# A change to a kernel

A Trainium2 kernel in raw Bass. Each change is traced through the code before it is run; then its result is given, and at the end why.

## The inputs

From the reference program:

~~~python
D_MODEL = 1024
BATCH = 1
SEQ = 1024
DEPTH = 2
CHUNK = 64
Q_BLOCK = 128
HEAD_DIM = 64
ROT_DIM = HEAD_DIM // 4
ROPE_THETA = 500000.0
EPS = 1e-6
N_FOX_HEADS = 8
N_DSA_HEADS = 8
N_IDX_HEADS = 8
IDX_DIM = 64
TOPK_MAX = 256
FOX_W = N_FOX_HEADS * HEAD_DIM
DSA_W = N_DSA_HEADS * HEAD_DIM
EVEN_SIZES = (FOX_W, FOX_W, FOX_W, N_FOX_HEADS,
              DSA_W, HEAD_DIM, HEAD_DIM,
              N_IDX_HEADS * IDX_DIM, IDX_DIM, N_IDX_HEADS)
EVEN_IN = FOX_W * 3 + N_FOX_HEADS + DSA_W + 2 * HEAD_DIM + N_IDX_HEADS * IDX_DIM + IDX_DIM + N_IDX_HEADS
EVEN_MIX = FOX_W + DSA_W
N_SWA_HEADS = 16
N_SWA_KV = 2
WINDOW = 128
WINDOW_CHUNKS = WINDOW // CHUNK
ODD_SIZES = (N_SWA_HEADS * HEAD_DIM, N_SWA_KV * HEAD_DIM, N_SWA_KV * HEAD_DIM)
ODD_IN = N_SWA_HEADS * HEAD_DIM + 2 * N_SWA_KV * HEAD_DIM
ODD_MIX = N_SWA_HEADS * HEAD_DIM
D_FF = 2816
CONV_W = 3
N_EVEN = (DEPTH + 1) // 2
N_ODD = DEPTH // 2
kernel_name = 'hybrid_fox_dsa_swa_convffn'
F32 = jnp.float32
def setup_inputs(seed: int = 0) -> dict:
    key = jax.random.key(seed)
    ks = jax.random.split(key, 16)
    n = jax.random.normal
    x = n(ks[0], (BATCH, SEQ, D_MODEL), F32)
    positions = (jax.random.randint(ks[1], (BATCH, 1), 0, 4096)
                 + jnp.arange(SEQ)[None, :]).astype(jnp.int32)
    norm_gains = 1.0 + 0.05 * n(ks[2], (DEPTH, 4, D_MODEL), F32)
    even_w_in = n(ks[3], (N_EVEN, D_MODEL, EVEN_IN), F32) * D_MODEL ** -0.5
    even_b_forget = 3.0 + 0.5 * n(ks[4], (N_EVEN, N_FOX_HEADS), F32)
    even_w_out = n(ks[5], (N_EVEN, EVEN_MIX, D_MODEL), F32) * EVEN_MIX ** -0.5
    odd_w_qkv = n(ks[6], (N_ODD, D_MODEL, ODD_IN), F32) * D_MODEL ** -0.5
    odd_sinks = 0.5 * n(ks[7], (N_ODD, N_SWA_HEADS), F32)
    odd_w_out = n(ks[8], (N_ODD, ODD_MIX, D_MODEL), F32) * ODD_MIX ** -0.5
    ffn_w_in = n(ks[9], (DEPTH, D_MODEL, 2 * D_FF), F32) * D_MODEL ** -0.5
    ffn_conv_w = n(ks[10], (DEPTH, CONV_W, 2 * D_FF), F32) * CONV_W ** -0.5
    ffn_conv_b = 0.01 * n(ks[11], (DEPTH, 2 * D_FF), F32)
    ffn_w_out = n(ks[12], (DEPTH, D_FF, D_MODEL), F32) * D_FF ** -0.5
    return {'x': x, 'positions': positions, 'norm_gains': norm_gains,
            'even_w_in': even_w_in, 'even_b_forget': even_b_forget, 'even_w_out': even_w_out,
            'odd_w_qkv': odd_w_qkv, 'odd_sinks': odd_sinks, 'odd_w_out': odd_w_out,
            'ffn_w_in': ffn_w_in, 'ffn_conv_w': ffn_conv_w, 'ffn_conv_b': ffn_conv_b,
            'ffn_w_out': ffn_w_out}
def setup_inputs(seed=0):
    import zlib
    import numpy as np
    out = dict(_drawn_inputs(seed))
    spreads = {}
    factors = {'odd_sinks': 8.0, 'ffn_conv_b': 4.343}
    for name, (base, spread) in spreads.items():
        noise = np.random.default_rng([zlib.crc32(name.encode()), seed]).standard_normal(out[name].shape)
        drawn = base * np.exp(spread * noise) if base else spread * noise
        out[name] = __import__('jax').numpy.asarray(drawn.astype(out[name].dtype))
    for name, factor in factors.items():
        out[name] = (out[name] * factor).astype(out[name].dtype)
    return out
~~~

## The kernel

This version passes the check below. Parts that the changes do not touch are left out, as marked.

~~~python
from contextlib import ExitStack
from itertools import accumulate
import numpy as np
import concourse.bass as bass
from concourse import mybir
F32 = mybir.dt.float32
F32R = mybir.dt.float32r
BF16 = mybir.dt.bfloat16
I32 = mybir.dt.int32
U32 = mybir.dt.uint32
ALU = mybir.AluOpType
ACT = mybir.ActivationFunctionType
AX = mybir.AxisListType
P = 128
T = 1024
D = 1024
KT = D // P
TB = T // P
HALF = 512
# ... lines 20 to 34 left out
K_FREQ, K_EPS, K_ONE, K_NROW, K_BIT, K_END = 768, 769, 770, 771, 780, 812
# ... lines 36 to 68 left out
    def sem(self, name):
        Stage.used.append(self.nc.alloc_semaphore(f"{self.name}_{name}"))
        return Stage.used[-1]
# ... lines 72 to 82 left out
def three_passes(pe, outs, w_hi, w_lo, x_hi, x_lo, first, last, onto=False):
# ... lines 84 to 99 left out
def swap_halves(sp, dst, src, landed):
    for base in (0, HD):
        for r in range(2):
            to, of = base + ROT // 2 * r, base + ROT // 2 * (1 - r)
            sp.dma_start(dst[to:to + ROT // 2, :], src[of:of + ROT // 2, :]).then_inc(landed, 16)
# ... lines 105 to 156 left out
def setup_stage(nc, block, g, x, positions, norm_gains, conv_w, conv_b, b_forget, consts, gain, act, fw):
    with Stage(nc, "setup") as st:
# ... lines 159 to 169 left out
        const_in, x_in, small_in, pos_in = st.sem("const_in"), [st.sem(f"x_in{b}") for b in range(TB)], st.sem("small_in"), st.sem("pos_in")
        gain_in = st.sem("gain_in")
# ... lines 172 to 177 left out
        def _(sp):
            xv = x[0].rearrange("(b p) d -> p b d", p=P)
            for b in range(TB):
                sp.dma_start(xin[:, b, :], xv[:, b, :]).then_inc(x_in[b], 16)
# ... lines 182 to 202 left out
        def _(sc):
            sc.dma_start(grow[:], gain.partition_broadcast(P)).then_inc(gain_in, 16)
# ... lines 205 to 211 left out
            def root(b):
                sc.wait_ge(x_in[b], 16)
                if b:
                    sc.wait_ge(sq_done, b)
                sc.activation(junk[:], xin[:, b, :], ACT.Square, accum_out=ss[:, b:b + 1]).then_inc(sq_done, 1)
                sc.wait_ge(sq_done, b + 1)
                sc.activation(std[:, b:b + 1], ss[:, b:b + 1], ACT.Sqrt, bias=g.const[:, K_EPS:K_EPS + 1],
                              scale=1.0 / D).then_inc(std_done, 1)
# ... lines 220 to 260 left out
        def _(dve):
# ... lines 262 to 266 left out
            def angles():
# ... lines 268 to 275 left out
                c2 = float(np.float32(np.round((two_pi - c1) * 2 ** 21) / 2 ** 21))
                c3 = two_pi - c1 - c2
                src = ang
                for c in (c1, c2, c3):
                    link(dve.scalar_tensor_tensor(out=red[:], in0=kturn[:], scalar=float(-c), in1=src[:],
                                                  op0=ALU.mult, op1=ALU.add))
                    src = red
# ... lines 283 to 291 left out
            dve.wait_ge(gain_in, 16)
# ... lines 293 to 321 left out
def even_front_stage(nc, block, g, fw, act, fqk, dq, fv, kk, dv, iw, isc, packs, select, rounds, pre, heads):
    N_KEY, N_MISC, N_IQ, N_FQK, N_DQ, N_FV = fw.N_KEY, fw.N_MISC, fw.N_IQ, fw.N_FQK, fw.N_DQ, fw.N_FV
    ROPED = [N_KEY] + [N_IQ + i for i in range(4)] + [N_DQ + i for i in range(4)]
# ... lines 325 to 344 left out
    with Stage(nc, "front") as st:
# ... lines 346 to 356 left out
        H = [slice(h * HALF, (h + 1) * HALF) for h in range(2)]
# ... lines 358 to 541 left out
        def _(pe):
# ... lines 543 to 607 left out
            values_lo(0, slice(0, 2)).then_inc(fv_done, 1)
            values_lo(1, slice(0, 4)).then_inc(fv_done, 1)
            for b in range(2, TB):
# ... lines 611 to 613 left out
                values_lo(b, slice(0, 4)).then_inc(fv_done, 1)
        @block.vector
        def _(dve):
# ... lines 617 to 619 left out
            def rope_part(n, part):
                r, dst, turned = ROPED.index(n) + 1, dest(n), turned_buffer(n)
                if part == 0:
                    dve.wait_ge(swapped[(r - 1) % 2], 64 * ((r - 1) // 2 + 1))
                    dve.tensor_tensor(dst, dst, g.cos[:], ALU.mult).then_inc(cos_done, 1)
                elif part == 1:
                    dve.tensor_tensor(turned, turned, g.sin[:], ALU.mult).then_inc(sin_done, 1)
                else:
                    dve.wait_ge(cos_done, r)
                    dve.wait_ge(sin_done, r)
                    dve.tensor_tensor(dst, dst, turned, ALU.add).then_inc(rope_done, 1)
# ... lines 631 to 707 left out
KB = 1024
class OddFront:
    N_KEY, N_Q, N_V, N_ALL = 0, 1, 9, 10
    ROPED = list(range(9))
    COLUMN = [C_OK] + [C_OQ + P * i for i in range(8)] + [C_OV]
    PAIRS, ROWS = 4, 8
# ... lines 714 to 723 left out
        self.x_src, self.x_mid, self.gains, self.ps = x_src, x_mid, gains, ps
        self.x_in, self.x_out, self.gain_in = x_in, x_out, gain_in
        self.sq1, self.iv1, self.sq2, self.iv2 = sq1, iv1, sq2, iv2
        self.mixed, self.summed, self.h_ready = mixed, summed, h_ready
        def at(nm, shape, dt, offset):
            return nc.alloc_sbuf_tensor_at(f"odd_{nm}", shape, dt, offset=offset)
# ... lines 730 to 755 left out
        self.g1, self.g2 = at("g1", [P, D], F32, fm_at), at("g2", [P, D], F32, fm_at + 4 * KB)
# ... lines 757 to 767 left out
        self.S, self.TR = ([ps[i][:, HALF * h:HALF * h + HALF] for h in range(2)] for i in (0, 1))
# ... lines 769 to 821 left out
    def sync(self, sp, load_up):
# ... lines 823 to 847 left out
        sp.dma_start(self.g1[:], self.gains[0].partition_broadcast(P)).then_inc(self.gain_in, 16)
        sp.dma_start(self.g2[:], self.gains[1].partition_broadcast(P)).then_inc(self.gain_in, 16)
        rows = self.x_src.rearrange("(b p) d -> b p d", p=P)
        for b in range(TB):
            if b == 0:
                sp.wait_ge(self.rope_done, len(self.ROPED))
            else:
                sp.wait_ge(self.x_out[(b - 1) % 2], 16 * ((b - 1) // 2 + 1))
                sp.wait_ge(self.h_ready, b)
            sp.dma_start(self.x[:], rows[b]).then_inc(self.x_in[b % 2], 16)
# ... lines 858 to 860 left out
    def scalar(self, sc, split_w):
# ... lines 862 to 921 left out
        def first(b):
# ... lines 923 to 926 left out
            if b >= self.BY_POOL:
                sc.wait_ge(self.sq1, b + 1)
                sc.activation(self.var[0][:, b:b + 1], self.ss[0][:, b:b + 1], ACT.Sqrt, bias=self.g.const[:, K_EPS:K_EPS + 1],
                              scale=1.0 / D).then_inc(self.root1, 1)
        def second(b):
            sc.wait_ge(self.summed, b + 1)
            sc.dma_start(self.x_mid.rearrange("(b p) d -> b p d", p=P)[b], self.x[:]).then_inc(self.x_out[b % 2], 16)
            sc.wait_ge(self.sq1, b + 1)
            sc.activation(self.junk[:], self.x[:], ACT.Square, accum_out=self.ss[1][:, b:b + 1]).then_inc(self.sq2, 1)
            if b >= self.BY_POOL:
                sc.wait_ge(self.sq2, b + 1)
                sc.activation(self.var[1][:, b:b + 1], self.ss[1][:, b:b + 1], ACT.Sqrt, bias=self.g.const[:, K_EPS:K_EPS + 1],
                              scale=1.0 / D).then_inc(self.root2, 1)
# ... lines 940 to 1013 left out
    def tensor(self, pe):
        N_KEY, N_V, N_Q, N_ALL, NG = self.N_KEY, self.N_V, self.N_Q, self.N_ALL, self.NG
        act, ident = self.act, self.g.const[:, K_ID:K_ID + P]
        H = [slice(h * HALF, (h + 1) * HALF) for h in range(2)]
# ... lines 1018 to 1127 left out
    def vector(self, dve, up_lo):
        N_KEY, N_V, N_Q, N_ALL, NG, g = self.N_KEY, self.N_V, self.N_Q, self.N_ALL, self.NG, self.g
        def rope(n):
            i = self.ROPED.index(n)
            r, dst, turned = i + 1, self.dest(n)[:], self.swap[i % 2][:]
            dve.wait_ge(self.swapped[i % 2], 64 * (i // 2 + 1))
            dve.tensor_tensor(dst, dst, g.cos[:], ALU.mult).then_inc(self.cos_done, 1)
# ... lines 1135 to 1137 left out
            dve.tensor_tensor(dst, dst, turned, ALU.add).then_inc(self.rope_done, 1)
# ... lines 1139 to 1189 left out
        def first(b):
            if b == 0:
                dve.wait_ge(self.gain_in, 32)
# ... lines 1193 to 1199 left out
            dve.wait_ge(self.x_in[b % 2], 16 * (b // 2 + 1))
# ... lines 1201 to 1429 left out
        def at(nm, shape, dt, offset):
            return nc.alloc_sbuf_tensor_at(f"pre_{nm}", shape, dt, offset=offset)
# ... lines 1432 to 1438 left out
def causal_stage(nc, block, g, ps, heads, dsa_keys, spare, steps, select, rounds, pre):
    parts = [(n, c, min(x["nk"], c + HALF)) for n, x in enumerate(steps) for c in range(0, x["nk"], HALF)]
    N, NPARTS = len(steps), len(parts)
    first = [next(j for j, p in enumerate(parts) if p[0] == n) for n in range(N)]
    last = [j - 1 for j in first[1:]] + [NPARTS - 1]
    RING, TURNS, AHEAD, EXP_AHEAD, NP, ROWS, GRP = 4, 2, 6, 4, 6, 8, 4
# ... lines 1445 to 1451 left out
    with Stage(nc, "mix") as st:
        banks = [x[:, c:c + HALF] for x in ps for c in (0, HALF)]
        TR, O, S = banks[0:TURNS], banks[TURNS:TURNS + 2], banks[TURNS + 2:TURNS + 2 + RING]
# ... lines 1455 to 1483 left out
        def pack_head_hi(act, h, what):
            x, r, k = heads[h]
            own, other = halves(r)
            if what == "own":
                act.wait_ge(S_ready, last[TB * (h - 1) - 1] + 1)
# ... lines 1489 to 1491 left out
            else:
                act.wait_ge(S_ready, last[TB * (h - 1) - 1] + 1)
# ... lines 1494 to 1528 left out
        def _(sp):
            sp.wait_ge(pre.fv_done, TB)
            for h in range(1, NH):
                if h >= 2:
                    sp.wait_ge(S_taken, last[TB * (h - 1) - 1] + 1)
# ... lines 1534 to 1551 left out
        def _(pe):
            def scores(j):
# ... lines 1554 to 1564 left out
                if j >= RING:
                    pe.wait_ge(S_taken, j - RING + 1)
# ... lines 1567 to 1605 left out
        def _(act):
            def exp(n):
                nk = steps[n]["nk"]
                act.wait_ge(S_taken, last[n] + 1)
                act.activation(prob[:, n % NP, 0:nk], prob[:, n % NP, 0:nk], ACT.Exp,
                               bias=low[:, n % ROWS, last[n] - first[n]:last[n] - first[n] + 1], scale=-1.0).then_inc(exp_done, 1)
# ... lines 1612 to 1634 left out
        def _(dve):
            def bias_max(j):
                n, c, e = parts[j]
                i = j - first[n]
                dve.wait_ge(S_ready, j + 1)
                if n >= NP and i == 0:
                    dve.wait_ge(T_ready, last[n - NP] + 1)
# ... lines 1642 to 1647 left out
                dve.tensor_tensor_reduce(prob[:, n % NP, c:e], S[j % RING][:, 0:e - c], bias(n, c, e), -0.125,
                                         low[:, n % ROWS, i - 1:i] if i else BIG, ALU.add, ALU.min,
                                         low[:, n % ROWS, i:i + 1]).then_inc(S_taken, 1)
            def copy(j):
                n, c, e = parts[j]
# ... lines 1653 to 1656 left out
            def normalise(grp):
                x, r = steps[grp * GRP], grp * GRP % ROWS
                dve.wait_ge(summed, last[grp * GRP + GRP - 1] + 1)
# ... lines 1660 to 1667 left out
            for j in range(NPARTS + AHEAD + BEHIND + 1):
# ... lines 1669 to 1675 left out
                while groups < N // GRP and last[groups * GRP + GRP - 1] + AHEAD + BEHIND <= j:
# ... lines 1677 to 1679 left out
def act_halves(nc, name, offset):
    act = Halves(*([nc.alloc_sbuf_tensor_at(f"{name}_{p}{h}", [P, KT, HALF], F32R, offset=offset + 32 * KB * h + 16 * KB * i)
                    for h in range(2)] for i, p in enumerate(("hi", "lo"))))
    act.offset = offset
    return act
def trunk_stage(nc, g, name, layer, act, w_mix, mix_rows, w_in, w_out, gains, x_src, x_mid, x_dst, onward, ps, odd_mixer=None, ahead=None, heads=None):
    PLAIN = 3
    NT_UP = 2 * PLAIN
    NS = FT - PLAIN
    NP = 7 * NS
    A11, S2, S1, S3, A12, S4, A22 = range(7)
    DT = FT // 2
    NQ = 7 * DT
    P1, P7, P6, P4, P5, P2, P3 = range(7)
    WHOLE = 5
# ... lines 1695 to 1699 left out
    def at(nm, shape, dt, offset):
        t = nc.alloc_sbuf_tensor_at(f"{name}_{nm}", shape, dt, offset=offset)
        size = int(np.prod(shape[1:])) * (2 if dt == BF16 else 4)
        ends[0] = max(ends[0], offset + size)
        return t
    if odd_mixer:
        G, SMALL, RING, Y, RAW = base, base + 90 * KB, base + 90 * KB + 512, base + 114 * KB + 512, base + 122 * KB + 512
        odd_input, act = act, act_halves(nc, "odd_act", base + 130 * KB + 512)
    else:
        RING, RAW, Y, G = base, base + 24 * KB, base + 32 * KB, base + 40 * KB
        SMALL = base + 128 * KB
    HALF_OF = act.offset
    whi = [at(f"whi{i}", [P, KT, P], F32R, RING + 8 * KB * i) for i in range(3)]
    wlo = [at(f"wlo{i}", [P, KT, P], F32R, RING + 8 * KB * i + 4 * KB) for i in range(3)]
    y = {x: at(f"y_{x}", [P, T], F32, Y + 4 * KB * i) for i, x in enumerate("gv")}
# ... lines 1715 to 1717 left out
    for i in (1, 2, 3):
        t_hi[i], t_lo[i] = (at(f"t{i}_{part}", [P, QUARTER, HALF], F32R, G + 16 * KB * (i - 1) + 8 * KB * j) for j, part in enumerate(("hi", "lo")))
        t_raw[i] = at(f"t{i}_raw", [P, QUARTER, HALF], F32, G + 16 * KB * (i - 1) + 8 * KB)
    t_hi[4], t_lo[4] = act.hi[1][:, 0:QUARTER, :], act.lo[1][:, 0:QUARTER, :]
    sums_of_x = [at(f"xsum{i}", [P, HALF], F32, G + a * KB) for i, a in enumerate((82, 84, 86, 76))]
    t4_sum = at("t4_sum", [P, QUARTER, HALF], F32, G + 68 * KB)
    raw_pair = [{x: at(f"raw_{x}", [P, KT, P], F32, G + 48 * KB + 4 * KB * i) for i, x in enumerate("gv")}, None]
    w_slots = [G + 56 * KB, G + 60 * KB] + [RING + 8 * KB * (c % 3) + 4 * KB * i for c in range(NT_UP - 3, NT_UP) for i in range(2)]
    NW, NB = len(w_slots), 8
    s_hi = [at(f"s_hi{i}", [P, QUARTER, P], F32R, a) for i, a in enumerate(w_slots)]
    s_lo = [at(f"s_lo{i}", [P, QUARTER, P], F32R, a + 2 * KB) for i, a in enumerate(w_slots)]
    w_sum = [at(f"w_sum{i}", [P, QUARTER, P], F32, G + 64 * KB + 2 * KB * i) for i in range(2)]
    up = {x: at(f"up_{x}", [P, T], F32, G + 68 * KB + 4 * KB * i) for i, x in enumerate("gv")}
    merged = at("merged", [P, HALF], F32, G + 76 * KB)
    gate_out = at("gate_out", [P, T], F32, G + 78 * KB)
    ss1, std1, inv1, ss2, std2, inv2 = (at(n, [P, 2 * TB], F32, SMALL + 64 * i)
                                        for i, n in enumerate(("ss1", "std1", "inv1", "ss2", "std2", "inv2")))
    mhi = at("mhi", [P, KT, D], F32R, G)
    mlo = at("mlo", [P, KT, D], F32R, G + 32 * KB)
    class Norm:
        def __init__(self, nm, rows, ring, th):
            self.g1, self.g2 = at(f"g1{nm}", [P, D], F32, rows), at(f"g2{nm}", [P, D], F32, rows + 4 * KB)
            self.x = [at(f"x{i}{nm}", [P, D], F32, ring + 4 * KB * i) for i in range(2)]
            self.junk = at(f"junk{nm}", [P, D], BF16, ring + 8 * KB)
            self.h = [at(f"h{i}{nm}", [P, D], F32, th + 4 * KB * i) for i in range(2)]
# ... lines 1743 to 1748 stand in the diff
    a_ring = [[at(f"a{part}{i}", [P, HALF], F32R, unit(u) + 2 * KB * j) for j, part in enumerate(("hi", "lo"))] for i, u in enumerate(A_AT)]
    b_ring = [[at(f"b{part}{i}", [P, HALF], F32R, unit(u) + 2 * KB * j) for j, part in enumerate(("hi", "lo"))] for i, u in enumerate(B_AT)]
    b_far = [[at(f"b{part}f{i}", [P, HALF], F32R, G + 66 * KB + 4 * KB * i + 2 * KB * j) for j, part in enumerate(("hi", "lo"))] for i in range(5)]
    b_end = [at(f"b{part}e", [P, HALF], F32R, G + 40 * KB + 2 * KB * j) for j, part in enumerate(("hi", "lo"))]
    b_last = [b_ring[(P3 * DT + j) % 3] for j in range(3)] + [a_ring[(P2 * DT + 8 + j) % 3] for j in range(2)] + b_far + [b_end]
    NR = 4
    raw_ring = [at(f"draw{i}", [P, HALF], F32, RAW + 2 * KB * i) for i in range(NR)]
    a11, a21, a22, a12 = quarters = [at(f"a{x}", [P, DT, HALF], F32, G + 22 * KB * i) for i, x in enumerate(("11", "21", "22", "12"))]
    s4_lo, s4_hi = (at(f"s4_{x}", [P, DT, HALF], F32R, G + a * KB) for a, x in ((0, "lo"), (44, "hi")))
    wt = at("wt", [P, DT, HALF], F32, R)
    c2 = at("c2", [P, TB // 2, D], F32, R + 32 * KB)
    c11 = at("c11", [P, TB // 2, HALF], F32, Y)
# ... lines 1761 to 1767 left out
    H = [slice(h * HALF, (h + 1) * HALF) for h in range(2)]
# ... lines 1769 to 1773 left out
    rows_of = lambda t: t.rearrange("(b p) d -> b p d", p=P)
    ident = g.const[:, K_ID:K_ID + P]
    with Stage(nc, name) as st:
        st.sb("arena", [P, (194 * KB + 512 if odd_mixer else 129 * KB) // 4])
        raw_in = [st.sem(f"raw_in{i}") for i in range(2 if odd_mixer else 4)]
        gain_in = [st.sem(f"gain_in{i}") for i in range(2)]
        x_in, x_out = [st.sem(f"x_in{i}") for i in range(2)], [st.sem(f"x_out{i}") for i in range(2)]
# ... lines 1781 to 1796 left out
        s_hi_done, s_lo_done, product_done = st.sem("s_hi_done"), st.sem("s_lo_done"), st.sem("product_done")
        first_done, merge_done, part_done, third_done, c11_done, c12_done, c21_done, c22_done = (
            st.sem(x) for x in ("first_done", "merge_done", "part_done", "third_done", "c11_done", "c12_done", "c21_done", "c22_done"))
        gated_out, gated_in, far_in = st.sem("gated_out"), [st.sem(f"gated_in{i}") for i in range(4)], [st.sem(f"far_in{i}") for i in range(4)]
        row_in, wt_in = [st.sem(f"row_in{i}") for i in range(NR)], [st.sem(f"wt_in{i}") for i in range(4)]
        a_hi, a_lo, b_hi, b_lo, s4_hi_done, s4_lo_done = (st.sem(x) for x in ("a_hi", "a_lo", "b_hi", "b_lo", "s4_hi", "s4_lo"))
        sum_done = st.sem("sum_done")
# ... lines 1804 to 1810 stand in the diff
                                     sq1, iv1, sq2, iv2, mixed, summed, h_ready)
        FIRST_STEPS = in_order("heads0 heads1 mix0 mix1 heads2 heads3 mix2 heads4 heads5 mix3 heads6 heads7 mix4 mix5 mix6 mix7")
        heads_bank = lambda b: ps[2 + b % 2].rearrange("p (k c) -> p k c", k=KT)
        last_in = lambda n, ring: n + (NP - 1 - n) // ring * ring
        slot_free = lambda u: last_in(2 + u, NW) + 1
        MIXES = 0 if odd else TB
        if ahead:
            next_in, next_hi, next_lo = [st.sem(f"next_in{i}") for i in range(2)], st.sem("next_hi"), st.sem("next_lo")
            next_raw = [at(f"next_raw{i}", [P, KT, P], F32, unit(2 + i)) for i in range(2)]
            next_w = [[at(f"next_{part}{i}", [P, KT, P], F32R, unit(u + j)) for i, u in enumerate((0, 4))] for j, part in enumerate(("hi", "lo"))]
# ... lines 1821 to 1823 left out
        def ps_bank(i):
            return ps[i // 2][:, H[i % 2]]
        def out_bank(p, b):
            return ps_bank(out_bank_index(p, b))
# ... lines 1828 to 1833 left out
        def a_slot(q):
            p, j = divmod(q, DT)
            return (s4_hi[:, j, :], s4_lo[:, j, :]) if p == P3 else [t[:] for t in a_ring[q % 3]]
        def b_slot(q):
            p, j = divmod(q, DT)
            return [t[:] for t in (b_last[j] if p == P3 else b_ring[q % 3])]
# ... lines 1840 to 1853 left out
        def wait_slot(eng, q, part):
            if q < 3:
                eng.wait_ge(product_done, slot_free((A_AT if part == "a" else B_AT)[q]))
            else:
                eng.wait_ge(step_done, q - 2)
        def steps_of(n):
            return n * DT
        sum_at = {}
        for q in range(-1, steps_of(P3)):
# ... lines 1863 to 1869 left out
        def out_bank_index(p, b):
            return (X_AT if p in (P1, P6, P5, P3) else Y_AT)[b]
        def out_h_of(b):
            return c2[:, b, :] if b < TB // 2 else n_out.h[b % 4][:]
# ... lines 1874 to 1888 left out
        with nc.Block() as block:
            @block.sync
            def _(sp):
                def load_gains(i, norm, first, second):
                    sp.dma_start(norm.g1[:], first.partition_broadcast(P)).then_inc(gain_in[i], 16)
                    if second is not None:
                        sp.dma_start(norm.g2[:], second.partition_broadcast(P)).then_inc(gain_in[i], 16)
                def load_x(n):
                    if n >= 2:
                        sp.wait_ge(x_out[n % 2], 16 * (n // 2))
                    if 2 <= n < TB + 2:
                        sp.wait_ge(h_ready, n - 1 if not odd or n < TB else TB)
                    elif n >= TB + 2 and onward:
                        sp.wait_ge(out_h, n - TB - 1)
                    src = rows_of(x_src if n < TB else x_mid)[n % TB]
                    sp.dma_start((n_mid if n < TB else n_out).x[n % 2][:], src).then_inc(x_in[n % 2], 16)
# ... lines 1905 to 1913 left out
                def load_pair(r):
# ... lines 1915 to 1918 left out
                    for j, x in enumerate("gv"):
# ... lines 1920 to 1926 left out
                def load_row(q):
# ... lines 1928 to 1930 left out
                    else:
                        sp.wait_ge(b_lo, q - NR + 1)
                    r = j if p in (P1, P7, P6) else DT + j
                    c = H[0] if p in (P2, P1, P6, P4) else H[1]
                    sp.dma_start(raw_ring[q % NR][:], wo[r * P:(r + 1) * P, c]).then_inc(row_in[q % NR], 16)
                def load_wt(j):
# ... lines 1937 to 1940 left out
                    sp.dma_start(wt[:, j, :], wo[(DT + j) * P:(DT + j + 1) * P, H[1]]).then_inc(wt_in[j % 4], 16)
                def load_quarter(i):
# ... lines 1943 to 1956 left out
                    sp.dma_start(quarters[x][:, j, :], gated_dram[f, :, H[h]]).then_inc(sems[u % 4], 16)
                def mix_loads():
                    for k in range(KT):
                        if k >= 4:
                            sp.wait_ge(mlo_done, k - 3)
                        for i, r in enumerate(mix_rows(k)):
# ... lines 1963 to 2000 left out
                for q in range(NR, NQ):
# ... lines 2002 to 2013 left out
                        load_quarter(3 * DT + q - 24)
                    for n, at_step in ((2, steps_of(P2) + 10), (3, steps_of(P3) + 3)):
                        if q == at_step:
                            load_x(TB + n)
                    if q == steps_of(P2) + 2:
                        sp.wait_ge(a_lo, steps_of(P5) + DT)
# ... lines 2020 to 2026 stand in the diff
                        sp.dma_start(next_raw[i][:], w.rearrange("(k p) c -> p k c", p=P)[:, :, columns[i]:columns[i] + P]).then_inc(next_in[i], 16)
                    load_x(n)
            @block.scalar
            def _(sc):
                def first(n, src):
                    sc.wait_ge(mix_ready, n + 1)
                    sc.activation(n_mid.junk[:], src[:], ACT.Square, accum_out=ss1[:, n:n + 1]).then_inc(sq1, 1)
                    sc.wait_ge(sq1, n + 1)
                    sc.activation(std1[:, n:n + 1], ss1[:, n:n + 1], ACT.Sqrt, bias=g.const[:, K_EPS:K_EPS + 1],
                                  scale=1.0 / D).then_inc(rt1, 1)
                def store_x(n):
                    sc.wait_ge(summed, n + 1)
                    sc.dma_start(rows_of(x_mid)[n], n_mid.x[n % 2][:]).then_inc(x_out[n % 2], 16)
                def second(n):
# ... lines 2041 to 2043 left out
                    sc.activation(std2[:, n:n + 1], ss2[:, n:n + 1], ACT.Sqrt, bias=g.const[:, K_EPS:K_EPS + 1],
                                  scale=1.0 / D).then_inc(rt2, 1)
                def split_h(n, src):
                    sc.wait_ge(turned, n + 1)
                    sc.activation(act.block(act.hi, n), src[:].rearrange("p (k c) -> p k c", k=KT), ACT.Copy).then_inc(hi_done, 1)
# ... lines 2049 to 2053 left out
                def step_hi(q):
                    p, j = divmod(q, DT)
                    if p < P3:
# ... lines 2057 to 2070 left out
                    if p in (P2, P1, P3):
# ... lines 2072 to 2080 left out
                    if p < P3 or j < 5:
                        wait_slot(sc, q, "b")
                    elif j < 10:
                        sc.wait_ge(a_lo, min(steps_of(P2) + 2 * (j - 5) + 2, steps_of(P3)))
                    sc.activation(b_slot(q)[0], b_source(q), ACT.Copy).then_inc(b_hi, 1)
                    if p in (P5, P2) and (q - steps_of(P5)) % 2 == 0:
                        n = (q - steps_of(P5)) // 2
                        sc.wait_ge(sum_done, sum_at["s4", n])
                        sc.wait_ge(a_lo, steps_of(P4) + DT)
                        sc.activation(s4_hi[:, n, :], a11[:, n, :], ACT.Copy).then_inc(s4_hi_done, 1)
                def keep(p, b):
                    sc.wait_ge(step_done, steps_of(p + 1))
                    dst, kept = {P1: (c11[:, b, :], p1_kept), P7: (c2[:, b, H[1]], p7_kept), P6: (c2[:, b, H[0]], u2_kept)}[p]
                    sc.activation(dst, out_bank(p, b), ACT.Copy).then_inc(kept, 1)
                def part_square(b):
                    sc.wait_ge(o11_done, b + 1)
                    sc.activation(n_out.junk[:, H[0]], c11[:, b, :], ACT.Square, accum_out=ss1[:, b:b + 1]).then_inc(part_sq, 1)
                    sc.wait_ge(part_sq, b + 1)
                def out_first(b):
                    n = TB + b
                    if b == 0:
                        sc.wait_ge(a_lo, steps_of(P5) + DT)
                    if b < TB // 2:
                        sc.wait_ge(o21_done, b + 1)
                        sc.wait_ge(o22_done, b + 1)
                        src, shift = c2[:, b, :], g.const[:, K_EPS:K_EPS + 1]
                    else:
                        sc.wait_ge(o12_done, b - TB // 2 + 1)
                        sc.wait_ge(part_ready, 1)
                        src, shift = out_bank(P3, b - TB // 2), std1[:, b - TB // 2:b - TB // 2 + 1]
                    sc.activation(n_out.junk[:] if b < TB // 2 else n_out.junk[:, H[0]], src, ACT.Square, accum_out=ss1[:, n:n + 1]).then_inc(out_sq1, 1)
                    sc.wait_ge(out_sq1, b + 1)
# ... lines 2113 to 2118 stand in the diff
                        return
                    sc.activation(n_out.junk[:], n_out.x[n % 2][:], ACT.Square, accum_out=ss2[:, n:n + 1]).then_inc(out_sq2, 1)
                    sc.wait_ge(out_sq2, b + 1)
                    sc.activation(std2[:, n:n + 1], ss2[:, n:n + 1], ACT.Sqrt, bias=g.const[:, K_EPS:K_EPS + 1],
                                  scale=1.0 / D).then_inc(out_rt2, 1)
                def out_split(b):
                    if not onward:
# ... lines 2126 to 2152 left out
                def tap_last(x, i):
                    if i < PLAIN:
                        u = 2 * i + "gv".index(x)
                        sc.wait_ge(tile_done, u + 1)
                        src = ps[u % 4]
                    else:
                        for part in (c11_done, c12_done) if x == "g" else (c21_done, c22_done):
                            sc.wait_ge(part, i - PLAIN + 1)
                        src = up[x]
                    if i:
                        sc.wait_ge(gate_done, i)
                    sc.activation(y[x][:], src[:], ACT.Identity, bias=biasw(x, i), scale=tapw(x, 2, i)).then_inc(tap2[x], 1)
# ... lines 2165 to 2167 left out
                def token_sums_hi(k):
                    for j, i in enumerate((1, 3, 2)):
# ... lines 2170 to 2183 left out
                def first_product(r):
# ... lines 2185 to 2187 left out
                    sc.activation(up["g"][:, H[0]], bank(7 * r + A11), ACT.Copy).then_inc(first_done, 1)
# ... lines 2189 to 2237 left out
                for q in range(5, steps_of(P2)):
                    step_hi(q)
                    for p in (P1, P7, P6):
                        if 0 <= q - steps_of(p + 1) - 2 < TB // 2:
                            keep(p, q - steps_of(p + 1) - 2)
                for what, b in LAST_STEPS:
                    if what == "step":
                        step_hi(steps_of(P2) + b)
# ... lines 2246 to 2249 left out
                    elif what == "second":
                        out_second(b)
                    elif what == "split":
                        out_split(b)
                    elif what == "next" and ahead:
                        sc.wait_ge(next_in[b], 16)
# ... lines 2256 to 2262 stand in the diff
                    pool.wait_ge(whi_done, u + 1)
                    pool.tensor_tensor(wlo[u % 3][:], raw_up[u % 2][:], whi[u % 3][:].bitcast(F32), ALU.subtract).then_inc(up_lo, 1)
                def s_lo_part(m):
                    r, q = divmod(m, 7)
                    pool.wait_ge(s_hi_done, m + 1)
                    pool.tensor_tensor(s_lo[m % NW][:], weight_of(r, q), s_hi[m % NW][:].bitcast(F32), ALU.subtract).then_inc(s_lo_done, 1)
# ... lines 2269 to 2275 left out
                for i in range(2):
                    pool.wait_ge(x_out[i], 16 * TB // 2)
# ... lines 2278 to 2288 left out
                for q in range(BY_POOL):
# ... lines 2290 to 2292 left out
                    pool.tensor_tensor(b_slot(q)[1], b_source(q), b_slot(q)[0].bitcast(F32), ALU.subtract).then_inc(b_lo, 1)
# ... lines 2294 to 2299 left out
            def _(pe):
                def turn(n, dst):
                    pe.wait_ge(h_ready, n + 1)
                    for k in range(KT):
                        mm = pe.transpose(dst[:, k * P:(k + 1) * P], n_mid.h[n % 2][:, k * P:(k + 1) * P], ident)
                    mm.then_inc(turned, 1)
                def up_half(u, h, between=None):
                    for k in range(KT):
                        if between is not None and k == KT // 2:
                            between()
                        mm = three_passes(pe, [ps[u % 4][:, H[h]]], whi[u % 3][:, k, :], wlo[u % 3][:, k, :],
                                          [act.hi[h][:, k, :]], [act.lo[h][:, k, :]], k == 0, k == KT - 1)
                    return mm
                def up_tile(u):
# ... lines 2314 to 2320 left out
                    for k in range(KT):
                        mm = three_passes(pe, [ps[u % 4][:, h] for h in H], whi[u % 3][:, k, :], wlo[u % 3][:, k, :],
# ... lines 2323 to 2356 left out
                def block_step(q, b):
                    p, j = divmod(q, DT)
                    (hi, lo), (w_hi, w_lo) = a_slot(q), b_slot(q)
                    tok = slice(b * P, (b + 1) * P)
                    if j == 0:
                        wait_out_bank(p, b)
                    return three_passes(pe, [out_bank(p, b)], hi[:, tok], lo[:, tok], [w_hi], [w_lo], j == 0 and p in (P2, P1, P7), j == DT - 1, onto=p in (P6, P4, P5, P3))
                def wait_step(q):
                    p, j = divmod(q, DT)
                    if p < P3:
# ... lines 2367 to 2369 left out
                    pe.wait_ge(b_lo, q + 1)
                def out_turn(b):
                    if not onward:
                        return
                    pe.wait_ge(out_h, b + 1)
                    for i in range(2 * b, 2 * b + 2):
# ... lines 2376 to 2378 left out
                        for k in range(4):
                            c = (4 * (i % 2) + k) * P
                            mm = pe.transpose(turn_bank(i)[:, k * P:(k + 1) * P], out_h_of(b)[:, c:c + P], ident)
# ... lines 2382 to 2453 left out
                for q in range(steps_of(P3) + WHOLE):
# ... lines 2455 to 2457 left out
                    mm.then_inc(step_done, 1)
                for b in range(TB // 2):
# ... lines 2460 to 2464 left out
                    mm.then_inc(o12_done, 1)
                out_turn(TB // 2)
                for i in range(2 if ahead else 0):
# ... lines 2468 to 2470 left out
                    else:
                        pe.wait_ge(out_mixed, TB // 2 + 1)
# ... lines 2473 to 2481 left out
            def _(dve):
                def mix(n, src):
                    if n == 0:
                        dve.wait_ge(gain_in[0], 32)
                    dve.wait_ge(rt1, n + 1)
                    dve.reciprocal(inv1[:, n:n + 1], std1[:, n:n + 1]).then_inc(iv1, 1)
# ... lines 2488 to 2492 left out
                def add(n):
                    dve.wait_ge(mixed, n + 1)
                    dve.wait_ge(x_in[n % 2], 16 * (n // 2 + 1))
# ... lines 2496 to 2508 left out
                def taps(x, i):
                    src = ps[(2 * i + "gv".index(x)) % 4] if i < PLAIN else up[x]
# ... lines 2511 to 2522 left out
                def x_sums(k):
                    for j, (h, row) in enumerate(((0, k), (1, k), (1, QUARTER + k), (0, QUARTER + k))):
# ... lines 2525 to 2528 left out
                def token_sums(k):
# ... lines 2530 to 2542 left out
                    for j, i in enumerate((1, 3, 2)):
# ... lines 2544 to 2556 left out
                def merge(r):
                    dve.wait_ge(first_done, r + 1)
                    dve.wait_ge(product_done, 7 * r + S2 + 1)
                    dve.tensor_tensor(merged[:], up["g"][:, H[0]], bank(7 * r + S2), ALU.add).then_inc(merge_done, 1)
                    dve.wait_ge(merge_done, r + 1)
                    dve.wait_ge(product_done, 7 * r + S1 + 1)
                    dve.tensor_tensor(up["g"][:, H[1]], merged[:], bank(7 * r + S1), ALU.add).then_inc(part_done, 1)
                def last_corner(r):
                    dve.wait_ge(part_done, r + 1)
                    dve.wait_ge(product_done, 7 * r + S3 + 1)
                    dve.tensor_tensor(up["v"][:, H[1]], up["g"][:, H[1]], bank(7 * r + S3), ALU.add).then_inc(c22_done, 1)
                    dve.tensor_tensor(up["v"][:, H[0]], merged[:], bank(7 * r + S3), ALU.add).then_inc(third_done, 1)
                def first_corner(r):
                    dve.wait_ge(product_done, 7 * r + A12 + 1)
                    dve.tensor_tensor(up["g"][:, H[0]], up["g"][:, H[0]], bank(7 * r + A12), ALU.add).then_inc(c11_done, 1)
                def upper_corner(r):
                    dve.wait_ge(product_done, 7 * r + S4 + 1)
                    dve.wait_ge(c22_done, r + 1)
                    dve.tensor_tensor(up["g"][:, H[1]], up["g"][:, H[1]], bank(7 * r + S4), ALU.add).then_inc(c12_done, 1)
                def lower_corner(r):
                    dve.wait_ge(product_done, 7 * r + A22 + 1)
                    dve.wait_ge(third_done, r + 1)
                    dve.tensor_tensor(up["v"][:, H[0]], up["v"][:, H[0]], bank(7 * r + A22), ALU.add).then_inc(c21_done, 1)
                def step_sums(q):
                    if q >= NQ:
# ... lines 2582 to 2597 left out
                def later_sums(q):
# ... lines 2599 to 2610 left out
                    elif p in (P5, P2) and (q - steps_of(P5)) % 2 == 0:
                        n = (q - steps_of(P5)) // 2
                        dve.wait_ge(s4_hi_done, n + 1)
                        dve.tensor_tensor(s4_lo[:, n, :], a11[:, n, :], s4_hi[:, n, :].bitcast(F32), ALU.subtract).then_inc(s4_lo_done, 1)
                def step_lo(q):
                    p, j = divmod(q, DT)
                    step_sums(q + 1)
                    if p < P3:
# ... lines 2619 to 2623 left out
                    dve.tensor_tensor(lo, b_source(q), hi.bitcast(F32), ALU.subtract).then_inc(b_lo, 1)
                    for n in range(LATE_FROM[q], LATE_FROM[q + 1]) if q < DT else (q,):
                        later_sums(n)
                def out11(b):
                    dve.wait_ge(p1_kept, b + 1)
                    dve.wait_ge(step_done, steps_of(P2 + 1))
                    dve.tensor_tensor(c11[:, b, :], c11[:, b, :], out_bank(P2, b), ALU.add).then_inc(o11_done, 1)
                def out21(b):
                    dve.wait_ge(u2_kept, b + 1)
                    dve.wait_ge(step_done, steps_of(P4 + 1))
                    dve.tensor_tensor(c2[:, b, H[0]], c2[:, b, H[0]], out_bank(P4, b), ALU.add).then_inc(o21_done, 1)
                def out22(b):
                    dve.wait_ge(p7_kept, b + 1)
                    dve.wait_ge(step_done, steps_of(P5 + 1))
                    dve.tensor_tensor(c2[:, b, H[1]], c2[:, b, H[1]], out_bank(P5, b), ALU.add).then_inc(o22_done, 1)
# ... lines 2639 to 2667 stand in the diff
                        return
                    dve.wait_ge(out_rt2, b + 1)
                    dve.reciprocal(inv2[:, n:n + 1], std2[:, n:n + 1]).then_inc(out_iv2, 1)
                    dve.wait_ge(out_iv2, b + 1)
                    dve.scalar_tensor_tensor(out=out_h_of(b), in0=n_out.x[n % 2][:], scalar=inv2[:, n:n + 1], in1=n_out.g2[:],
                                             op0=ALU.mult, op1=ALU.mult).then_inc(out_h, 1)
                def out_split(b):
                    if not onward:
# ... lines 2676 to 2708 left out
                for i in range(2):
                    dve.wait_ge(x_out[i], 16 * TB // 2)
# ... lines 2711 to 2742 left out
                dve.wait_ge(b_lo, BY_POOL)
# ... lines 2744 to 2747 left out
                for q in range(5, steps_of(P2)):
                    step_lo(q)
                    if 0 <= q - steps_of(P4 + 1) - 2 < TB // 2:
                        out21(q - steps_of(P4 + 1) - 2)
                for what, b in LAST_STEPS:
                    if what == "step":
                        step_lo(steps_of(P2) + b)
# ... lines 2755 to 2760 left out
                    elif what == "mix":
                        out_mix(b)
                    elif what == "add":
                        out_add(b)
# ... lines 2765 to 2769 left out
def build(nc, x, positions, norm_gains, even_w_in, even_b_forget, even_w_out, odd_w_qkv, odd_sinks, odd_w_out,
# ... lines 2771 to 2775 left out
    with Stage(nc, "main") as st:
# ... lines 2777 to 2784 left out
        x_mid = nc.dram_tensor("x_mid", [T, D], F32).ap()
# ... lines 2786 to 2854 left out
~~~

## The check

Each version is built for the chip and then run in the instruction-level simulator with its race detector on. The run must end, and the outputs must be finite and agree with the reference within bounds. A version can fail by a data race, a semaphore race, a deadlock, NaN or inf, wrong values, a read of memory that it has not written, or a refusal by the build. The simulator fills memory that was never written with NaN and refuses most reads of bytes that still belong to an earlier tile. The race detector takes semaphore waits and drains, with what follows from them, as order. Queue order serves between TensorE's matmuls and transposes, except in the row-tile case below; on another engine it does not order a compute instruction's write after an earlier compute instruction's read, whatever the distance. It also counts as data races, when nothing orders them, two engines on one PSUM bank and 32-partition quadrant, reads included; two matmuls from different row tiles of one tiling mode into one bank and quadrant; and two Pool instructions in which different Q7 cores both read or both write the same 16 partitions, the cores being counted from each operand's start partition. A wait on an engine's compute instruction covers its earlier compute instructions. Most reads of SBUF or PSUM bytes last written under another tensor's name are refused, padding included.

## Change 1, to the kernel above

~~~diff
--- before.py
+++ after.py
@@ -1743,6 +1743,7 @@
     R = HALF_OF
     n_mid = Norm("m", G + 64 * KB, G + 72 * KB, Y)
     n_out = Norm("o", G + 22 * KB, G + 30 * KB, RAW)
+    last_x = None if onward else at("x_last", [P, D], F32, RING + 4 * KB)
     n_out.h += [at(f"h{i}o", [P, D], F32, G + 4 * KB * (i - 2)) for i in (2, 3)]
     unit = lambda u: RING + 4 * KB * u
     A_AT, B_AT = (3, 5, 1), (4, 0, 2)
@@ -1804,7 +1805,9 @@
         step_done, p1_kept, p7_kept, u2_kept = (st.sem(x) for x in ("step_done", "p1_kept", "p7_kept", "u2_kept"))
         o11_done, o21_done, o22_done, o12_done = (st.sem(x) for x in ("o11_done", "o21_done", "o22_done", "o12_done"))
         part_sq, part_ready = st.sem("part_sq"), st.sem("part_ready")
+        tail_in, tail_out = (None, None) if onward else (st.sem("tail_in"), st.sem("tail_out"))
         out_sq1, out_rt1, out_iv1, out_mixed, out_summed = (st.sem(f"out_{x}") for x in ("sq1", "rt1", "iv1", "mixed", "summed"))
+        out_gained = st.sem("out_gained")
         out_sq2, out_rt2, out_iv2, out_h, out_turned, out_hi, out_lo = (st.sem(f"out_{x}") for x in ("sq2", "rt2", "iv2", "h", "turned", "hi", "lo"))
         odd = odd_mixer and OddFront(nc, g, st, base, odd_input, act, *odd_mixer, w_mix, mix_rows, x_src, x_mid, gains, ps,
                                      ([ss1, ss2], [std1, std2], [inv1, inv2]), x_in, x_out, gain_in[0],
@@ -2020,7 +2023,10 @@
                         load_gains(1, n_out, gains[2], gains[3])
                         load_x(TB)
                         load_x(TB + 1)
-                for n in range(TB + 4, 2 * TB):
+                if not onward:
+                    sp.wait_ge(step_done, steps_of(P3))
+                    sp.dma_start(last_x[:], rows_of(x_mid)[TB - 1]).then_inc(tail_in, 16)
+                for n in range(TB + 4, 2 * TB if onward else 2 * TB - 1):
                     for i in range(2 if ahead and n == TB + 4 else 0):
                         w, columns = ahead
                         sp.wait_ge(step_done, steps_of(P3) + WHOLE)
@@ -2113,6 +2119,11 @@
                     sc.activation(std1[:, n:n + 1], ss1[:, n:n + 1], ACT.Sqrt, bias=shift, scale=1.0 / D).then_inc(out_rt1, 1)
                 def out_second(b):
                     n = TB + b
+                    if b == TB - 1 and not onward:
+                        for i, h in enumerate(H):
+                            sc.wait_ge(out_summed, TB + i)
+                            sc.dma_start(rows_of(x_dst)[b][:, h], last_x[:, h]).then_inc(tail_out, 16)
+                        return
                     sc.wait_ge(out_summed, b + 1)
                     sc.dma_start(rows_of(x_dst)[b], n_out.x[n % 2][:]).then_inc(x_out[n % 2], 16)
                     if not onward:
@@ -2256,7 +2267,9 @@
                         sc.wait_ge(step_done, steps_of(P3) + WHOLE)
                         sc.activation(next_w[0][b][:], next_raw[b][:], ACT.Copy).then_inc(next_hi, 1)
                 for i in range(2):
-                    sc.wait_ge(x_out[i], 16 * TB)
+                    sc.wait_ge(x_out[i], 16 * (TB if onward or i == 0 else TB - 1))
+                if not onward:
+                    sc.wait_ge(tail_out, 32)
             @block.gpsimd
             def _(pool):
                 def lo(u):
@@ -2639,29 +2652,46 @@
                 def part_bias():
                     dve.wait_ge(part_sq, TB // 2)
                     dve.tensor_scalar(std1[:, 0:TB // 2], ss1[:, 0:TB // 2], 1.0 / D, EPS, ALU.mult, ALU.add).then_inc(part_ready, 1)
-                def out_mix(b):
+                def root(b):
                     n = TB + b
-                    if b == 0:
-                        dve.wait_ge(gain_in[1], 32 if onward else 16)
                     dve.wait_ge(out_rt1, b + 1)
                     dve.reciprocal(inv1[:, n:n + 1], std1[:, n:n + 1]).then_inc(out_iv1, 1)
                     dve.wait_ge(out_iv1, b + 1)
+                def out_mix(b):
+                    n, later = TB + b, b - TB // 2
+                    if b == 0:
+                        dve.wait_ge(gain_in[1], 32 if onward else 16)
+                    if later < 0:
+                        root(b)
+                        dve.scalar_tensor_tensor(out=out_h_of(b), in0=c2[:, b, :], scalar=inv1[:, n:n + 1], in1=n_out.g1[:],
+                                                 op0=ALU.mult, op1=ALU.mult).then_inc(out_mixed, 1)
+                        return
+                    if later >= 2:
+                        dve.wait_ge(step_done, steps_of(P3) + WHOLE)
+                    else:
+                        dve.wait_ge(b_lo, NQ)
+                    dve.tensor_tensor(out_h_of(b)[:, H[0]], c11[:, later, :], n_out.g1[:, H[0]], ALU.mult).then_inc(out_gained, 1)
+                    dve.wait_ge(out_sq1, b + 1)
+                    dve.tensor_tensor(out_h_of(b)[:, H[1]], out_bank(P3, later), n_out.g1[:, H[1]], ALU.mult).then_inc(out_mixed, 1)
+                def out_add(b):
+                    n, whole = TB + b, slice(0, D)
                     if b < TB // 2:
-                        parts = [(out_h_of(b), c2[:, b, :], slice(0, D))]
+                        dve.wait_ge(out_mixed, b + 1)
+                        dve.wait_ge(x_in[n % 2], 16 * (n // 2 + 1))
+                        dve.tensor_tensor(n_out.x[n % 2][:], n_out.x[n % 2][:], out_h_of(b), ALU.add).then_inc(out_summed, 1)
+                        return
+                    root(b)
+                    dve.wait_ge(out_gained, b - TB // 2 + 1)
+                    dve.wait_ge(out_mixed, b + 1)
+                    last = b == TB - 1 and not onward
+                    if last:
+                        dve.wait_ge(tail_in, 16)
                     else:
-                        if b >= TB // 2 + 2:
-                            dve.wait_ge(step_done, steps_of(P3) + WHOLE)
-                        else:
-                            dve.wait_ge(b_lo, NQ)
-                        parts = [(out_h_of(b)[:, H[0]], c11[:, b - TB // 2, :], H[0]), (out_h_of(b)[:, H[1]], out_bank(P3, b - TB // 2), H[1])]
-                    for dst, src, c in parts:
-                        mixed_now = dve.scalar_tensor_tensor(out=dst, in0=src, scalar=inv1[:, n:n + 1], in1=n_out.g1[:, c], op0=ALU.mult, op1=ALU.mult)
-                    mixed_now.then_inc(out_mixed, 1)
-                def out_add(b):
-                    n = TB + b
-                    dve.wait_ge(out_mixed, b + 1)
-                    dve.wait_ge(x_in[n % 2], 16 * (n // 2 + 1))
-                    dve.tensor_tensor(n_out.x[n % 2][:], n_out.x[n % 2][:], out_h_of(b), ALU.add).then_inc(out_summed, 1)
+                        dve.wait_ge(x_in[n % 2], 16 * (n // 2 + 1))
+                    x = last_x if last else n_out.x[n % 2]
+                    for c in H if last else (whole,):
+                        dve.scalar_tensor_tensor(out=x[:, c], in0=out_h_of(b)[:, c], scalar=inv1[:, n:n + 1], in1=x[:, c],
+                                                 op0=ALU.mult, op1=ALU.add).then_inc(out_summed, 1)
                 def out_scale(b):
                     n = TB + b
                     if not onward:
~~~

### Trace

1. The hunks, in order.
- `last_x`: new [128, 1024] fp32 tensor "x_last" at `RING + 4 * KB`, only when `not onward`.
- New semaphores `tail_in`, `tail_out` (not onward) and `out_gained` (always).
- Sync: loads `x_mid` row 7 into `last_x` after `step_done >= steps_of(P3)`; drops `load_x(15)` when not onward.
- Scalar `out_second(7)`: two half stores from `last_x`, on `out_summed` 8 and 9, raising `tail_out`.
- Scalar tail: `x_out[1]` target lowered to 112, plus `tail_out >= 32`.
- Vector: the reciprocal moves into `root`; for b >= 4 `out_mix` multiplies by the gain only, and `out_add` applies `inv1` and adds.

2. Constants. TB = 8. D_FF = 2816 gives FT = 22, DT = 11, NQ = 77. With `P1, P7, P6, P4, P5, P2, P3 = range(7)`, `steps_of(P2)` = 55, `steps_of(P3)` = 66, plus WHOLE = 71. PE's loop `range(steps_of(P3) + WHOLE)` raises `step_done` to 71, which agrees with the passing waits on 71.

3. Who owns the bytes of `last_x`? `RING + 4 * KB` is `unit(1)`, 4096 bytes. With `A_AT = (3, 5, 1)` that is `a_ring[2]` (hi and lo, 2 KiB each); earlier it is also `wlo[0]` and one `w_slots` pair. `a_slot(q)` gives `a_ring[q % 3]` for q < 66, so `a_ring[2]` serves q = 2, 5, ..., 62, 65. PE reads it last in step 65, and `step_done >= 66` covers that read. The writers of that slot precede PE's read through the waits of `wait_step`, whose a-part lines are left out. The early tenants were released through `wait_slot` at q = 2. For q >= 66 `a_slot` returns `s4_hi`, `s4_lo`. As an a-operand the unit is free at 66.

4. Does `b_last` reuse unit 1 in the P3 steps? `b_last[0:3]` = `b_ring[(66 + j) % 3]` = `b_ring[0..2]`, units 4, 0, 2. `b_last[3:5]` = `a_ring[(55 + 8 + j) % 3]` = `a_ring[63 % 3]`, `a_ring[64 % 3]` = `a_ring[0]`, `a_ring[1]`, units 3 and 5. `b_far` and `b_end` lie in G. Units 0, 2, 3, 4, 5 are taken and unit 1 is not. With `ahead`, `next_raw` takes units 2, 3 and `next_w` units 0, 1, 4, 5, so `next_w[1][0]` would sit on unit 1. The call of `trunk_stage` is left out; `ahead` splits weights for a following stage, and `not onward` marks the stage with no following normalisation, so nothing printed pairs them. No collision follows from the printed lines.

5. First write and source of `last_x`. The DMA writes all 4096 bytes per partition under "x_last" before DVE reads, ordered by `dve.wait_ge(tail_in, 16)`; one DMA feeds that semaphore. Was `x_mid` row 7 stored? Store 7 raises `x_out[1]` as its fourth increment, to 64. Earlier on SP, `load_x(TB + 1)` runs `sp.wait_ge(x_out[1], 16 * (9 // 2))` = 64, and `load_x(11)` waits for 80. SP has passed both before the new DMA, so row 7 has landed.

6. Can the new SP wait block? It comes after the q loop, whose last loads include `load_x(11)` at q = 69, needing output store 1. `step_done` 66 depends on rows up to q = 65, all issued before. The following `load_x(12..14)` wait on `x_out` 96, 96, 112, that is output stores b = 2, 3, 4, which the passing loop also required after rows to q = 76 were issued; those rows are issued after step 66's inputs, so the added wait adds no cycle.

7. `x_out` and `x_in` counts when not onward. `x_out[0]`: four middle stores plus b = 0, 2, 4, 6 give 128 = `16 * TB`. `x_out[1]`: four plus b = 1, 3, 5 give 112 = `16 * (TB - 1)`. `tail_out`: two DMAs, waited only at the full 32. The dropped `load_x(15)` takes with it a wait on `x_out[1] >= 112`, now made by scalar at its end, and the increment of `x_in[1]` to 128, whose only printed waiter was `out_add(7)`, now on `tail_in`. The counts match.

8. `out_summed`. b = 0..6 raise it once each to 7. For b = 7, `for c in H` raises 8 then 9. Scalar waits `TB + 0` = 8 before storing `last_x[:, H[0]]` and 9 before `H[1]`. The first store reads columns 0..511 while DVE writes 512..1023: disjoint bytes. One engine increments, and each value belongs to one instruction. With onward, b = 7 is a single whole instruction reaching 8, which meets `sc.wait_ge(out_summed, b + 1)`.

9. PSUM bank of `out_bank(P3, later)`. Scalar's `out_first(b)` reads it in the Square that raises `out_sq1`, after `sc.wait_ge(o12_done, b - 3)`. The Trainium skill's "PSUM — Partial Sum Buffer" page states that two engines on one bank and quadrant collide even when both only read. The old wait on `out_rt1` is gone from this path; is the DVE read still behind the scalar read? `dve.wait_ge(out_sq1, b + 1)` stands directly before it: for b = 4 value 5, the Square of b = 4, and through it PE's finished write. Later PE use of the bank waits on `out_mixed` (`TB // 2 + 1` printed), still raised by the bank's reader. One input is in PSUM, one in SBUF, output in SBUF, which VectorE allows.

10. The H[0] product now runs before any wait on scalar's `out_first(b)`. It reads `c11[:, later, :]`, written by DVE's own `out11(later)` with `o11_done`. Is that same-engine read ordered? `part_square` waits `o11_done`, and `part_bias` runs `dve.wait_ge(part_sq, TB // 2)` on DVE, which covers all four `out11`. Scalar's `out_first(4)` needs `part_ready`, and the old `out_mix(4)` waited on `out_rt1` 5, so `part_bias` must precede `out_mix(4)` in DVE's order or the passing version would hang. The edge holds for b = 4..7. The gain `n_out.g1` was waited at b = 0.

11. The write into `out_h_of(b)` = `n_out.h[b % 4]`. b = 4, 5 use `h[0]`, `h[1]` at RAW, over `raw_ring`; `dve.wait_ge(b_lo, NQ)` is kept and covers its readers. b = 6, 7 use `h[2]`, `h[3]` at G to G + 8 KiB, over `s4_lo` rows 0..3, read by PE in steps 66..69; `step_done >= 71` is kept. Each h slot is used once in the output phase. The earlier issue loses no needed order.

12. `out_add` for b >= 4. `root(b)` waits `out_rt1 >= b + 1`, writes `inv1[:, n]`, waits `out_iv1`. The counter still rises once per b; `LAST_STEPS` is left out, and add(b) follows mix(b) by its `out_mixed` wait. `out_gained >= b - 3` (1 for b = 4, 4 for b = 7) and `out_mixed >= b + 1` cover both halves of h. With onward, `out_scale` overwrites h after `out_rt2`, which follows `out_summed`. `root` waits only on scalar's Sqrt, which needed nothing later from DVE before the change either.

13. Values. Old: x + (src · inv) · g. New: (src · g) · inv + x, fp32 throughout; only rounding differs. The [128, 1] fp32 scalar and all SBUF operands start at partition 0. No space is added beyond RING; at most three more semaphores, and the total cannot be formed from the printed lines.

14. Weighing. No fault is found on the printed lines. The riskiest new access is the DMA into unit 1, closed by `sp.wait_ge(step_done, steps_of(P3))` together with `b_last` skipping `a_ring[2]`; next is the DVE read of the P3 bank, closed by `dve.wait_ge(out_sq1, b + 1)`. Residual risk lies in the unseen step order and the semaphore total. The version is expected to pass.

Verdict before the run: it passes the check (chance of passing: 82 in 100).

### Result

The version passed the check. It also gave the right result on a Trainium2 chip.

## Why change 1 passed

A near version failed with a data race:

~~~text
PsumBankConflict: PSUM bank conflict (core 0): Activation READ(trunk_ps1) and the earlier DVE READ(trunk_ps1) both use PSUM bank 2, partitions 0-31, and nothing orders them: the earlier instruction is DVE instruction #1600 and engine Activation is only synchronized with DVE instructions through #1596.
Prior Instruction I-15718 : DVE TensorTensor wait:S[l0_o12_done]>=1 out=[dt.float32@l0_h0o_7811_set+512:[[1024, 128], [1, 512]]] in=[dt.float32@trunk_ps1_set:[[1024, 128], [1, 512]], dt.float32@l0_g1o_7806_set+512:[[1024, 128], [1, 512]]] op=AluOpType.mult  update:S[l0_out_mixed]++1
[cut]
~~~

From that version to this one:

~~~diff
--- before.py
+++ after.py
@@ -2672,5 +2672,5 @@
                         dve.wait_ge(b_lo, NQ)
                     dve.tensor_tensor(out_h_of(b)[:, H[0]], c11[:, later, :], n_out.g1[:, H[0]], ALU.mult).then_inc(out_gained, 1)
-                    dve.wait_ge(o12_done, later + 1)
+                    dve.wait_ge(out_sq1, b + 1)
                     dve.tensor_tensor(out_h_of(b)[:, H[1]], out_bank(P3, later), n_out.g1[:, H[1]], ALU.mult).then_inc(out_mixed, 1)
                 def out_add(b):
~~~

The most fragile place is the new `dve.tensor_tensor(out_h_of(b)[:, H[1]], out_bank(P3, later), ...)`. ScalarE's Square in `out_first(b)` reads the same bank for b >= 4. In the passing kernel `dve.wait_ge(out_rt1, b + 1)` stood before the DVE read and covered that Square; the change moved this wait into `root`, which `out_add` calls later. `dve.wait_ge(out_sq1, b + 1)` restores the order: value 5 for b = 4 comes from that Square, which itself waits on `o12_done` 1, so PE's write is covered too.

The rule is in the Trainium skill's "PSUM — Partial Sum Buffer": two engines on one bank and quadrant collide even when both only read. The message agrees.

The near version waited on `o12_done >= later + 1`, which orders DVE behind PE only, so both readers are released by the same increment. The message names that DVE instruction (`wait:S[l0_o12_done]>=1`, output `l0_h0o`, update `l0_out_mixed`), which is b = 4, and an Activation read of `trunk_ps1`, bank 2, likely the Square of `out_first(4)`. Its effect on a chip: not run.

The other risk, the `last_x` load into `unit(1)`, is closed because `a_ring[2]` is last read in step 65, `sp.wait_ge(step_done, steps_of(P3))` waits for 66, and `b_last` takes only `a_ring[0]` and `a_ring[1]`.

The trace in hindsight. Step 9 decided it: it saw the `out_rt1` wait leave the path and closed the read-read bank collision with `dve.wait_ge(out_sq1, b + 1)`, the line the near version lacks. Step 3 rested on left-out lines of `wait_step`, step 4 on a guess that `ahead` is never given with `not onward`, step 12 on the unprinted `LAST_STEPS` (step 10 drew its order from the earlier version not hanging), and step 13 left the semaphore total open. The pass settles these doubts for this build: no race on unit 1 was reported, the step order ran to the end, and the added semaphores fit.

To carry over. When a change moves a wait away from a VectorE read of a PSUM bank, list every other engine that touches that bank, readers included, and check that a remaining wait orders them. A wait on the matmul's semaphore alone does not order two readers.
